# A change to a kernel

A Trainium2 kernel in raw Bass. Each change is traced through the code before it is run; then its result is given, and at the end why.

## The inputs

From the reference program:

~~~python
D_MODEL = 1024
BATCH = 1
SEQ = 1024
DEPTH = 2
DEC_BATCH = 8
DEC_SEQ = 16
PAST_LEN = 256
CHUNK = 64
Q_BLOCK = 128
HEAD_DIM = 64
FOX_HEADS = 4
FOX_DIM = FOX_HEADS * HEAD_DIM
FORGET_BIAS_INIT = 3.0
MLA_HEADS = 8
MLA_NOPE = 64
MLA_ROPE = 32
MLA_V = 64
MLA_Q_RANK = 256
MLA_KV_RANK = 128
MLA_DIM = MLA_HEADS * MLA_V
ROPE_THETA = 10000.0
SWA_HEADS = 4
SWA_KV_HEADS = 2
SWA_DIM = SWA_HEADS * HEAD_DIM
WINDOW = 128
WINDOW_CHUNKS = WINDOW // CHUNK
REL_BUCKETS = 32
REL_MAX_DIST = 128
D_MIX = FOX_DIM + MLA_DIM + SWA_DIM
D_FF = 4 * D_MODEL
SPLIT_SIZES = (FOX_DIM, FOX_DIM, FOX_DIM, FOX_HEADS,
               MLA_Q_RANK, MLA_KV_RANK, MLA_ROPE,
               SWA_DIM, SWA_KV_HEADS * HEAD_DIM, SWA_KV_HEADS * HEAD_DIM)
D_IN = sum(SPLIT_SIZES)
NEG_INF = -1e30
EPS = 1e-6
kernel_name = 'hybrid_fox_mla_swa_stream_step'
_drawn_inputs = setup_inputs
def setup_inputs(seed: int = 0) -> dict:
    key = jax.random.key(seed)
    ks = jax.random.split(key, 23)
    nrm = lambda k, shape, scale=1.0: scale * jax.random.normal(k, shape, jnp.float32)
    swa_len = min(WINDOW, PAST_LEN)
    return {
        'x_prompt': nrm(ks[0], (BATCH, SEQ, D_MODEL)),
        'x_sample': nrm(ks[1], (DEC_BATCH, DEC_SEQ, D_MODEL)),
        'cache_fox_k': nrm(ks[2], (DEPTH, DEC_BATCH, PAST_LEN, FOX_HEADS, HEAD_DIM)),
        'cache_fox_v': nrm(ks[3], (DEPTH, DEC_BATCH, PAST_LEN, FOX_HEADS, HEAD_DIM)),
        'cache_fox_logf': jax.nn.log_sigmoid(FORGET_BIAS_INIT + nrm(ks[4], (DEPTH, DEC_BATCH, PAST_LEN, FOX_HEADS))),
        'cache_mla_ckv': nrm(ks[5], (DEPTH, DEC_BATCH, PAST_LEN, MLA_KV_RANK)),
        'cache_mla_krope': nrm(ks[6], (DEPTH, DEC_BATCH, PAST_LEN, MLA_ROPE)),
        'cache_swa_k': nrm(ks[7], (DEPTH, DEC_BATCH, swa_len, SWA_KV_HEADS, HEAD_DIM)),
        'cache_swa_v': nrm(ks[8], (DEPTH, DEC_BATCH, swa_len, SWA_KV_HEADS, HEAD_DIM)),
        'w_in': nrm(ks[9], (DEPTH, D_MODEL, D_IN), D_MODEL ** -0.5),
        'b_forget': FORGET_BIAS_INIT + nrm(ks[10], (DEPTH, FOX_HEADS), 0.5),
        'g_q_a': 1.0 + nrm(ks[11], (DEPTH, MLA_Q_RANK), 0.05),
        'w_uq': nrm(ks[12], (DEPTH, MLA_Q_RANK, MLA_HEADS * (MLA_NOPE + MLA_ROPE)), MLA_Q_RANK ** -0.5),
        'g_kv_a': 1.0 + nrm(ks[13], (DEPTH, MLA_KV_RANK), 0.05),
        'w_ukv': nrm(ks[14], (DEPTH, MLA_KV_RANK, MLA_HEADS * (MLA_NOPE + MLA_V)), MLA_KV_RANK ** -0.5),
        'swa_sinks': nrm(ks[15], (DEPTH, SWA_HEADS), 0.5),
        'w_out': nrm(ks[16], (DEPTH, D_MIX, D_MODEL), D_MIX ** -0.5),
        'g_attn': 1.0 + nrm(ks[17], (DEPTH, D_MODEL), 0.05),
        'g_mlp': 1.0 + nrm(ks[18], (DEPTH, D_MODEL), 0.05),
        'w_up': nrm(ks[19], (DEPTH, D_MODEL, D_FF), D_MODEL ** -0.5),
        'w_down': nrm(ks[20], (DEPTH, D_FF, D_MODEL), D_FF ** -0.5),
        'rel_bias': nrm(ks[21], (REL_BUCKETS, SWA_HEADS), 0.5),
        'g_final': 1.0 + nrm(ks[22], (D_MODEL,), 0.05),
    }
def setup_inputs(seed=0):
    import zlib
    import numpy as np
    out = dict(_drawn_inputs(seed))
    spreads = {}
    factors = {'g_q_a': 8.0, 'swa_sinks': 38.98}
    for name, (base, spread) in spreads.items():
        noise = np.random.default_rng([zlib.crc32(name.encode()), seed]).standard_normal(out[name].shape)
        drawn = base * np.exp(spread * noise) if base else spread * noise
        out[name] = __import__('jax').numpy.asarray(drawn.astype(out[name].dtype))
    for name, factor in factors.items():
        out[name] = (out[name] * factor).astype(out[name].dtype)
    return out
~~~

## The kernel

This version passes the check below. Parts that the changes do not touch are left out, as marked.

~~~python
from contextlib import ExitStack
import concourse.bass as bass
from concourse import mybir
ALU = mybir.AluOpType
ACT = mybir.ActivationFunctionType
AX_X = mybir.AxisListType.X
F32 = mybir.dt.float32
F32R = mybir.dt.float32r
BF16 = mybir.dt.bfloat16
P = 128
D = 1024
DEPTH = 2
NPT = 8
NT = NPT + 1
TOK = NT * P
# ... lines 16 to 18 left out
FOX_H, MLA_H, SWA_H = 4, 8, 4
ROPE, QR, KVR = 32, 256, 128
# ... lines 21 to 47 left out
HEADS = {"fox": FOX_H, "swa": SWA_H, "mla": MLA_H}
# ... lines 49 to 51 left out
def key_tiles(kind, t):
    return list(range(max(0, t - 1), t + 1)) if kind == "swa" else list(range(t + 1))
def head_stride(kind, t):
# ... lines 55 to 57 left out
    return w if kind == "mla" else 256
def score_column(kind, t, g):
    if kind == "fox" and head_stride(kind, t) == 256:
# ... lines 61 to 65 left out
UNITS = []
for _t in range(NPT):
    _fox, _swa = tile_units("fox", _t), tile_units("swa", _t)
# ... lines 69 to 72 left out
    UNITS += _rest + tile_units("mla", _t)
def is_attn(u):
    return UNITS[u][3] > 0
def key_blocks(u):
    return key_tiles(UNITS[u][0], UNITS[u][1])
ATTN, CHUNK0 = {}, {}
_chunks = 0
for _u in range(len(UNITS)):
    if is_attn(_u):
        ATTN[_u] = len(ATTN)
        CHUNK0[_u] = _chunks
        _chunks += (len(key_blocks(_u)) * UNITS[_u][3] + 3) // 4
NATTN, NCHUNK = len(ATTN), _chunks
UNIT_OF = {a: u for u, a in ATTN.items()}
GROUPS = []
for _u in ATTN:
    if UNITS[_u][3] == 1 and UNITS[_u][2] % 2:
        GROUPS[-1].append(_u)
    else:
        GROUPS.append([_u])
GROUP_OF = {_u: g for g, us in enumerate(GROUPS) for _u in us}
TILE_END = [sum(1 for us in GROUPS if UNITS[us[0]][1] <= _t) for _t in range(NPT)]
NPTB = 8
def chunks_of(u):
    blocks = [(g, b) for g in range(UNITS[u][3]) for b in key_blocks(u)]
    return [(CHUNK0[u] + i, blocks[4 * i:4 * i + 4]) for i in range((len(blocks) + 3) // 4)]
def scores_behind(kind, t):
    return max(u for u, unit in enumerate(UNITS) if unit[0] == kind and unit[1] == t) + 1
def group_of_chunk(ch):
    return GROUP_OF[max(u for u in ATTN if CHUNK0[u] <= ch)]
def group_ending(u):
    return GROUP_OF[u] if u in GROUP_OF and GROUPS[GROUP_OF[u]][-1] == u else None
ITEMS = [("mla", s) for s in range(STREAMS)] + [("swa", p) for p in range(4)] + [("fox", p) for p in range(4)]
KINDS = ("mla", "swa", "fox")
FIRST = {kind: ITEMS.index((kind, 0)) for kind in KINDS}
NI = len(ITEMS)
# ... lines 109 to 115 stand in the diff
    def __init__(self, sem, per_layer, before=0):
        self.sem, self.per_layer, self.before = sem, per_layer, before
    def at(self, layer, k):
        return layer * self.per_layer + (k + self.before)
class Chain:
    def __init__(self, eng, steps, layer):
        self.eng, self.steps, self.layer, self.k = eng, steps, layer, 0
    def link(self, ins):
        self.k += 1
        ins.then_inc(self.steps.sem, 1)
        self.eng.wait_ge(self.steps.sem, self.steps.at(self.layer, self.k))
    def close(self):
        assert self.k == self.steps.per_layer, (self.steps.sem, self.k)
def hybrid_step(nc, a, c, o):
    (y_p, y_s, fk_p, fv_p, lf_p, ckv_p, kr_p, sk_p, sv_p, fk_s, fv_s, lf_s, ckv_s, kr_s, sk_s, sv_s) = o
    with ExitStack() as ctx:
        first = 16512
        def at(name, offset, shape, dt=F32):
            return nc.alloc_sbuf_tensor_at(name, shape, dt, offset=first + offset)
        RING = 0
        RAW = RING + NSLOT * 8192
        HT = RAW + 2 * 4096
        Z = HT + 2 * KC * TOK * 4
        PERSIST = Z + 76800
        END = 229344 - first
        w_hi = [at(f"w_hi{i}", RING + i * 8192, [P, 1024], F32R) for i in range(NSLOT)]
        w_lo = [at(f"w_lo{i}", RING + i * 8192 + 4096, [P, 1024], F32R) for i in range(NSLOT)]
        raw = [at(f"w_raw{i}", RAW + i * 4096, [P, 1024]) for i in range(2)]
        hT_hi = at("hT_hi", HT, [P, 2, KC, 512], F32R)
        hTs_hi = at("hTs_hi", HT + 32768, [P, KC, P], F32R)
        hT_lo = at("hT_lo", HT + 36864, [P, 2, KC, 512], F32R)
        hTs_lo = at("hTs_lo", HT + 69632, [P, KC, P], F32R)
# ... lines 148 to 164 left out
        one = keep("one", [P, 1])
# ... lines 166 to 175 left out
        rinv = keep("rinv", [P, 4, 8])
# ... lines 177 to 181 left out
        NRM = Z + 41472
        LATT = NRM + 20480
        qkTf = at("qkTf", Z, [P, 4, TOK])
        Vf = at("Vf", Z + 18432, [P, NT, 256])
        qkTs = at("qkTs", Z + 27648, [P, 3, TOK])
# ... lines 187 to 237 left out
        pbuf = [at(f"pbuf{i}", RING + i * 4096 if i < 3 else NRM, [P, NPT * P]) for i in range(4)]
# ... lines 239 to 251 left out
        qzf = [at(f"qzf{i}", (RING + 47104, HT + 71296)[i], [P, FOX_H, P]) for i in range(2)]
        qzs = [at(f"qzs{i}", NRM + 8192 + i * 2048, [P, SWA_H, P]) for i in range(2)]
# ... lines 254 to 292 left out
        def signal(name, per_layer, before=0):
            return Signal(ctx.enter_context(nc.semaphore(name)), per_layer, before)
# ... lines 295 to 307 left out
        stg_tp = signal("stg_transposed", 18)
        stg_ev = signal("stg_transposed_copied", 18)
        stg_out = [signal(f"stg_out{i}", 16 * n) for i, n in enumerate((6, 5))]
        cs_in = signal("cos_sin_in", 0)
        small_in = signal("biases_in", 16 * 10)
        gains_in = signal("latent_gains_in", 16 * 4)
        tables_in = signal("wukv_bias_in", 16 * 4)
        qmask_in = signal("mla_query_mask_in", 16 * NPT)
        prep_out = signal("prep_out", 16 * 10)
        latss = signal("lat_msq_done", 18)
        latrs = signal("lat_rstd_done", 1)
        lat_ok = signal("lat_normalised", NT)
        kr_ok = signal("kr_rotated", 1)
        lf_neg = signal("forget_neg_abs", 1)
        lf_ln = signal("forget_ln", 1)
        lf_ok = signal("logf_done", 1)
        lat_tp = signal("lat_transposed", NT)
        lat_ev = signal("lat_copied", NT)
        kpe_ev = signal("kpe_copied", NT)
        lb_ok = signal("lb_done", NPT)
        nb_mm = signal("nb_product", NPT)
        nb_ok = signal("nb_done", NPT)
        kv_mm = signal("kv_product", 24)
        kv_dve = signal("kv_copied_dve", 12)
        kv_act = signal("kv_copied_act", 12)
        sc_mm = signal("scores_ready", len(UNITS))
        sm_done = signal("probs_ready", len(UNITS))
        max_done = signal("max_done", NATTN)
        qz_ok = signal("padded_queries_copied", 2 * NPT)
        has_waited = signal("dve_has_waited", 0)
        rope_ok = signal("q_rotated", NT)
        pt_mm = signal("probs_transposed", NCHUNK)
# ... lines 340 to 345 stand in the diff
        cache_in = {"mla": signal("cache_mla_in", 16 * (3 + STREAMS)), "swa": signal("cache_swa_in", 16 * 10),
                    "fox": signal("cache_fox_in", 16 * 5)}
        st_q = signal("stream_queries", 2)
        st_act = signal("stream_masks_act", 2)
        wk_mm = signal("wuk_transposed", 1)
        wk_ev = signal("wuk_copied", 1)
        ql_mm = signal("q_latent_product", 1)
        ql_ev = signal("q_latent_copied", 1)
        skt_mm = signal("cache_keys_transposed", NI)
        skt_ev = signal("cache_keysT_copied", NI)
        ssc = signal("stream_scores_ready", NI)
        smax = signal("stream_max_done", NI)
        sexp = signal("stream_probs_ready", NI)
        snorm = signal("stream_probs_normalised", NI)
        spt = signal("stream_probs_transposed", NI)
        spt_ev = signal("stream_probsT_copied", NI)
        spv = signal("stream_values_product", NI)
        acc_ev = signal("stream_out_copied", 3)
        ol_mm = signal("stream_latent_out_product", 1)
        mixin_in = [signal(f"mixin_in{i}", 16 * 2) for i in range(4)]
        x_in = [signal(f"x_in{t}", 32, before=16) for t in range(NT)]
        g2_in = signal("g2_in", 16)
        m_hi = signal("mixT_hi", NT)
        m_lo = signal("mixT_lo", NT)
        out_mm = signal("out_product", 18)
        out_ev = signal("out_added", 18)
        ss2, rs2, h2, tp2, hi2, lo2 = [signal(n, NT) for n in
                                       ("msq2_done", "rstd2_done", "h2_done", "h2_transposed", "hT2_hi", "hT2_lo")]
        xm_out = [signal(f"x_mid_out{i}", 16 * n) for i, n in enumerate((2, NT - 2))]
        bf_ok = signal("hT_copied", 4)
        t1f_ok, t2f_ok, t1_hi, t1_lo, t2_hi, t2_lo, t34f = [
            signal(n, 4) for n in ("T1_formed", "T2_formed", "T1_hi", "T1_lo", "T2_hi", "T2_lo", "T3_T4_formed")]
# ... lines 378 to 398 left out
        dve_chain = signal("dve_chain", DVE_CHAIN)
# ... lines 400 to 440 left out
        gF_view = a["g_final"].rearrange("(o d) -> o d", o=1).broadcast_to([P, D])
# ... lines 442 to 467 left out
        def _(sp):
# ... lines 469 to 478 left out
            for l in range(DEPTH):
# ... lines 480 to 488 left out
                load(g1_bc[:], a["g_attn"][l].unsqueeze(0).broadcast_to([P, D]), g1_in)
# ... lines 490 to 504 left out
                load(b_bc[:], a["b_forget"][l].unsqueeze(0).broadcast_to([P, FOX_H]), small_in)
                load(sink_bc[:], a["swa_sinks"][l].unsqueeze(0).broadcast_to([P, SWA_H]), small_in)
                for r in range(P // NEW):
                    h = r % SWA_H
                    load(sink_rows[r * NEW:(r + 1) * NEW, :],
                         a["swa_sinks"][l][h:h + 1].unsqueeze(0).broadcast_to([NEW, 1]), small_in)
# ... lines 511 to 513 left out
                load(gq_bc[:], a["g_q_a"][l].unsqueeze(0).broadcast_to([P, QR]), gains_in)
                load(gkv_bc[:], a["g_kv_a"][l].unsqueeze(0).broadcast_to([P, KVR]), gains_in)
# ... lines 516 to 519 left out
                load(kTm[QK_M:QK_X], c["mask_mla_k"].unsqueeze(1).broadcast_to([NPT, MLA_H, NPT * P]), tables_in)
                def query_mask(t):
                    load(qTm[t % 2][QK_M:QK_X], c["mask_mla_q"][t].unsqueeze(1).broadcast_to([NPT, MLA_H, P]), qmask_in)
# ... lines 523 to 549 left out
                for s in range(STREAMS):
                    load(ckv_c[:, s], a["cache_mla_ckv"][l, s].rearrange("(a p) d -> p a d", p=P), cache_in["mla"])
                load(kr_c[:].rearrange("p s a d -> p (s a) d"),
                     a["cache_mla_krope"][l].rearrange("s (a p) d -> p (s a) d", p=P), cache_in["mla"])
                load(lf_c[:].rearrange("p s a h -> p (s a) h"),
                     a["cache_fox_logf"][l].rearrange("s (a p) h -> p (s a) h", p=P), cache_in["mla"])
                load(winM_f[:], c["mask_window"], cache_in["mla"])
                for dst, src in ((sk_c, "cache_swa_k"), (sv_c, "cache_swa_v")):
                    load(dst[:], a[src][l].rearrange("s p h d -> p s (h d)"), cache_in["swa"])
                sp.wait_ge(sc_mm.sem, sc_mm.at(l, len(UNITS)))
                load(fk_c[:].rearrange("p s a n -> p (s a) n"),
                     a["cache_fox_k"][l].rearrange("s (a p) h d -> p (s a) (h d)", p=P), cache_in["fox"])
                sp.wait_ge(o_ev.sem, o_ev.at(l, len(GROUPS)))
                load(mix_d[NPT - 1], omixT[(NPT - 1) % 2][:].rearrange("p k n -> p (k n)"), mix_out[(NPT - 1) % 2])
                for half in range(2):
                    for h in range(SWA_H):
                        r0 = 64 * half + NEW * h
                        load(bias_rows[r0:r0 + NEW, :],
                             bass.AP(skew_h, h * 384 + 127, [[SWA_H * 384 - 1, NEW], [1, 144]]), cache_in["swa"])
                load(triU[:], c["tri"], cache_in["fox"])
                load(triN[:], c["tri_new"], cache_in["fox"])
                load(maskF_f[:], c["mask_fox_new"], cache_in["fox"])
                load(fv_c[:].rearrange("p s a n -> p (s a) n"),
                     a["cache_fox_v"][l].rearrange("s (a p) h d -> p (s a) (h d)", p=P), cache_in["fox"])
# ... lines 574 to 582 left out
                sp.wait_ge(spv.sem, spv.at(l, NI))
# ... lines 584 to 597 left out
                load(g2_bc[:], a["g_mlp"][l].unsqueeze(0).broadcast_to([P, D]), g2_in)
# ... lines 599 to 732 left out
        def _(pool):
# ... lines 734 to 739 left out
            for l in range(DEPTH):
                chain = Chain(pool, pool_chain, l)
                def rsqrt(dst, ms, done):
                    chain.link(nc.gpsimd.tensor_tensor(dst, ms, epsc[:, 0:dst.shape[-1]], ALU.add))
# ... lines 744 to 760 left out
                    if i not in DVE_LO:
                        lo(i, i % NSLOT, 2 * SLABS_IN[i // 4][1])
                pool.wait_ge(latss.sem, latss.at(l, 18))
                rsqrt(lat_rs[:].rearrange("p t e -> p (t e)"), lat_ms[:].rearrange("p t e -> p (t e)"), latrs)
                pool.wait_ge(lf_ok.sem, lf_ok.at(l, 1))
                pool.wait_ge(z_mm.sem, z_mm.at(l, 36))
                for t in range(NPT):
                    if t >= 2:
                        pool.wait_ge(nb_mm.sem, nb_mm.at(l, t - 1))
                    nc.gpsimd.tensor_tensor(lb[t % 2][:], logf[:, t, :].unsqueeze(2).broadcast_to([P, FOX_H, P]),
                                            minus8[:].unsqueeze(2).broadcast_to([P, FOX_H, P]),
                                            ALU.mult).then_inc(lb_ok.sem, 1)
                def pad_zeros(bufs, other):
                    for buf in bufs:
                        for r in range(2):
                            nc.gpsimd.memset(buf[64 * r:64 * r + 64, other(1 - r), :], 0.0)
                def pad_queries(dst, src, planes, t):
                    for r in range(2):
                        rows = slice(64 * r, 64 * r + 64)
                        last = nc.gpsimd.tensor_copy(dst[t % 2][rows, planes(r), :], src[rows, 0:2, toks[t]])
                    last.then_inc(qz_ok.sem, 1)
                def fox_planes(r):
                    return slice(r, FOX_H, 2)
                def swa_planes(r):
                    return slice(2 * r, 2 * r + 2)
                pool.wait_ge(nb_mm.sem, nb_mm.at(l, NPT))
                pool.wait_ge(lat_ok.sem, lat_ok.at(l, NT))
                pad_zeros(qzf, fox_planes)
                pool.wait_ge(stg_ev.sem, stg_ev.at(l, 2 * NT))
                pad_queries(qzf, qkTf, fox_planes, 0)
                pad_queries(qzf, qkTf, fox_planes, 1)
                pool.wait_ge(lat_ev.sem, lat_ev.at(l, NT))
                pool.wait_ge(prep_out.sem, prep_out.at(l, 16 * 10))
# ... lines 794 to 804 stand in the diff
                    i = u - 4
                    cols = quarter(i)
                    pool.wait_ge(t1_hi.sem, t1_hi.at(l, i + 1))
                    nc.gpsimd.tensor_tensor(hT_lo[:, 1, 0:4, cols], t1f[:], hT_hi[:, 1, 0:4, cols],
                                            ALU.subtract).then_inc(t1_lo.sem, 1)
                    pool.wait_ge(t2f_ok.sem, t2f_ok.at(l, i + 1))
                    nc.gpsimd.tensor_tensor(Bf[:, 0:4, cols], T2f[:, :, cols], Bf[:, 0:4, cols], ALU.subtract)
                    nc.gpsimd.tensor_tensor(Bf[:, 4:8, cols], Bf[:, 4:8, cols], T2f[:, :, cols],
                                            ALU.subtract).then_inc(t34f.sem, 1)
                def up_low(T, o):
                    pool.wait_ge(up_hi.sem, up_hi.at(T, o + 1))
                    nc.gpsimd.tensor_tensor(wq_lo[o % 4][:], up_source(o)[:], wq_hi[o % 4][:],
                                            ALU.subtract).then_inc(up_lo.sem, 1)
                def down_low(T, o):
                    pool.wait_ge(b_hi.sem, b_hi.at(T, o + 1))
                    k = B_SLOT[o]
                    nc.gpsimd.tensor_tensor(wq_lo[k][:], down_b_source(o)[:], wq_hi[k][:],
                                            ALU.subtract).then_inc(b_lo.sem, 1)
                def down_sums_12(T, s):
                    W = 2 * NS * l + NS + s
                    for q in (0, 1):
                        pool.wait_ge(wr_in[q].sem, wr_in[q].at(W, 16))
                    nc.gpsimd.tensor_tensor(bsum[0][:], rq[1][:], rq[0][:], ALU.subtract).then_inc(b_form.sem, 1)
                    pool.wait_ge(wr_in[3].sem, wr_in[3].at(W, 16))
                    pool.wait_ge(b_form.sem, b_form.at(T, 1))
                    nc.gpsimd.tensor_tensor(bsum[1][:], rq[3][:], bsum[0][:], ALU.subtract).then_inc(b_form.sem, 1)
                def down_sum_3(T):
                    pool.wait_ge(b_lo.sem, b_lo.at(T, 4))
                    pool.wait_ge(b_form.sem, b_form.at(T, 2))
                    nc.gpsimd.tensor_tensor(bsum[0][:], rq[3][:], rq[1][:], ALU.subtract).then_inc(b_form.sem, 1)
                def down_sum_4(T, s):
                    pool.wait_ge(b_lo.sem, b_lo.at(T, 3))
                    pool.wait_ge(wr_in[2].sem, wr_in[2].at(2 * NS * l + NS + s, 16))
# ... lines 838 to 880 left out
                chain.close()
# ... lines 882 to 889 left out
        def _(act):
# ... lines 891 to 895 left out
            for l in range(DEPTH):
                chain = Chain(act, act_chain, l)
# ... lines 898 to 981 left out
                for s in range(1, 4):
# ... lines 983 to 986 left out
                    for t in range(NT):
# ... lines 988 to 999 left out
                        if s == 3 and t == 5:
                            act.wait_ge(lf_neg.sem, lf_neg.at(l, 1))
                            chain.link(nc.scalar.activation(ff_l[:], ff_l[:], ACT.Exp))
                            nc.scalar.activation(ff_l[:], ff_l[:], ACT.Ln, bias=one[:, 0:1]).then_inc(lf_ln.sem, 1)
                for t in range(NT):
                    act.wait_ge(lat_ev.sem, lat_ev.at(l, t + 1))
                    src = bank(t % 2)[64:96, 384:512]
                    if t < NPT:
                        nc.scalar.copy(kTm[64:96, :, toks[t]], src.unsqueeze(1).broadcast_to([ROPE, MLA_H, P])
# ... lines 1009 to 1014 left out
                for i in range(len(UNITS) + LAG):
                    if i >= LAG_T and i - LAG_T < len(UNITS) and is_attn(i - LAG_T):
# ... lines 1017 to 1023 left out
                    if i < len(UNITS):
                        kind, t, h0, heads = UNITS[i]
                        S = bank(2 * (i % 2), 2)
                        if kind == "q1":
                            act.wait_ge(sc_mm.sem, sc_mm.at(l, i + 1))
                            nc.scalar.copy(qtok[:].rearrange("p (b g) d -> p b (g d)", b=2),
                                           S.rearrange("p (b n) -> p b n", b=2)[:, :, 0:384]).then_inc(sm_done.sem, 1)
                        elif kind == "q2":
                            act.wait_ge(sc_mm.sem, sc_mm.at(l, i + 1))
                            nc.scalar.mul(qTm[t % 2][0:QK_M], S[0:QK_M, :].rearrange("p (h n) -> p h n", h=MLA_H),
                                          -SCALE_M if t < NPT else 1.0).then_inc(sm_done.sem, 1)
                        else:
                            n = ATTN[i]
                            w = len(key_blocks(i)) * P
                            act.wait_ge(max_done.sem, max_done.at(l, n + 1))
                            if kind == "swa":
                                nc.scalar.activation(es[:, n % 4, 0:heads], es[:, n % 4, 0:heads], ACT.Exp)
                            for g in range(heads):
                                probs = pbuf[n % 4][:, g * w:(g + 1) * w]
                                c0 = score_column(kind, t, g)
                                last = nc.scalar.activation(
                                    probs, S[:, c0:c0 + w] if kind == "mla" else probs, ACT.Exp,
                                    bias=negm[:, n % 4, g:g + 1], scale=-1.0, accum_out=den[:, n % 4, g:g + 1])
                            last.then_inc(sm_done.sem, 1)
                    if i == len(UNITS) + 2:
# ... lines 1049 to 1051 left out
                    if i >= LAG and group_ending(i - LAG) is not None:
                        n = group_ending(i - LAG)
                        kind, t, h0, _ = UNITS[GROUPS[n][0]]
                        pairs = sum(UNITS[u][3] for u in GROUPS[n]) // 2
# ... lines 1056 to 1058 left out
                        c0 = {"fox": 0, "mla": 2, "swa": 6}[kind] + h0 // 2
# ... lines 1060 to 1067 left out
                act.wait_ge(cache_in["mla"].sem, cache_in["mla"].at(l, cache_in["mla"].per_layer))
                nc.scalar.copy(winM[:], winM_f[:]).then_inc(st_act.sem, 1)
                for i in range(NI + 3):
                    if i == 1:
                        act.wait_ge(st_q.sem, st_q.at(l, 1))
                    if i == FIRST["fox"]:
                        act.wait_ge(cache_in["fox"].sem, cache_in["fox"].at(l, cache_in["fox"].per_layer))
# ... lines 1075 to 1081 left out
                    if i < NI:
# ... lines 1083 to 1086 left out
                        if ITEMS[i][0] == "fox":
                            nc.scalar.copy(kc[:], kt).then_inc(skt_ev.sem, 1)
                        elif ITEMS[i][0] == "swa":
# ... lines 1090 to 1093 left out
                    if 1 <= i <= NI:
# ... lines 1095 to 1097 left out
                        w = 256 if kind == "swa" else 384
                        probs = pbufS[n % 3][:, 0:w]
                        act.wait_ge(smax.sem, smax.at(l, n + 1))
                        if kind == "swa":
                            nc.scalar.activation(es[c4], sink_rows[:, 0:1], ACT.Exp, bias=negm[c4])
                        nc.scalar.activation(probs, probs if kind == "swa" else bank(2 + n % 2)[:, 0:w], ACT.Exp,
                                             bias=negm[c4],
                                             scale={"fox": SCALE64, "swa": 1.0, "mla": SCALE_M}[kind],
                                             accum_out=den[c4]).then_inc(sexp.sem, 1)
                    if i == NI + 1:
                        act.wait_ge(st_q.sem, st_q.at(l, 2))
                        mix_high(0)
                    if i >= 3 and (i - 3 == NI - 1 or ITEMS[i - 3][0] != ITEMS[i - 2][0]):
                        act.wait_ge(spv.sem, spv.at(l, i - 2))
                        kind = ITEMS[i - 3][0]
                        if kind == "swa":
                            act.wait_ge(ol_mm.sem, ol_mm.at(l, 1))
                            nc.scalar.copy(mixTs[:, 2:6, :], bank(7).rearrange("p (k n) -> p k n", k=4))
                        if kind == "fox":
                            hi(PC_IN + 3, (PC_IN + 3) % NSLOT, 1024, [])
                            mix_high(1)
                        if kind == "mla":
# ... lines 1120 to 1122 left out
                        else:
                            for h in range(4):
                                src_half, dst_half = (h % 2, h % 2) if kind == "fox" else (h // 2, h % 2)
                                acc = bank(6 + h // 2) if kind == "fox" else bank(6)
                                last = nc.scalar.copy(
                                    mixTs[64 * dst_half:64 * dst_half + 64, h // 2 + (0 if kind == "fox" else 6), :]
# ... lines 1129 to 1160 left out
                def down_a_high(T, o, freed):
# ... lines 1162 to 1165 left out
                    raws, high, _ = down_a(o)
# ... lines 1167 to 1281 left out
                chain.close()
# ... lines 1283 to 1289 left out
        def _(dve):
# ... lines 1291 to 1293 left out
            nc.vector.tensor_copy(relbb[:], relb[:].unsqueeze(2).broadcast_to([32, SWA_H, P])).then_inc(pro_tab.sem, 1)
            def last_norm(n):
# ... lines 1296 to 1299 left out
                nc.vector.scalar_tensor_tensor(x[:, t, :], x[:, t, :], rstd[:, t:t + 1], gF_bc[:], ALU.mult,
                                               ALU.mult).then_inc(fin["yF_dve"].sem, 1)
            for l in range(DEPTH):
                chain = Chain(dve, dve_chain, l)
                def scale_row(t, src, g, dst, rs, done):
                    dve.wait_ge(rs.sem, rs.at(l, t + 1))
                    nc.vector.scalar_tensor_tensor(dst, src, rstd[:, t:t + 1], g, ALU.mult,
                                                   ALU.mult).then_inc(done.sem, 1)
# ... lines 1308 to 1318 left out
                def stg_copy(m):
                    dve.wait_ge(stg_tp.sem, stg_tp.at(l, m + 1))
                    src = bank(6 + m % 2).rearrange("p (k n) -> p k n", k=4)
                    if m < NT:
                        nc.vector.tensor_copy(qkTf[:, :, toks[m]], src).then_inc(stg_ev.sem, 1)
                    else:
                        nc.vector.tensor_copy(qkTs[:, :, toks[m - NT]], src[:, 0:3, :]).then_inc(stg_ev.sem, 1)
# ... lines 1326 to 1347 left out
                b4 = b_bc[:].unsqueeze(1).broadcast_to([P, NT, FOX_H])
                chain.link(nc.vector.tensor_scalar(nsink[:], sink_bc[:], -1.0, None, ALU.mult))
                chain.link(nc.vector.tensor_tensor(ff_t[:], ffz[:], b4, ALU.add))
                chain.link(nc.vector.tensor_scalar(ff_l[:], ff_t[:], -1.0, None, ALU.mult))
# ... lines 1352 to 1355 left out
                nc.vector.tensor_tensor(krt[:, 0], x1, sin, ALU.mult)
                chain.link(nc.vector.tensor_tensor(krt[:, 1], x2, sin, ALU.mult))
                nc.vector.tensor_tensor(x1, x1, cos, ALU.mult)
                chain.link(nc.vector.tensor_tensor(x2, x2, cos, ALU.mult))
# ... lines 1360 to 1365 left out
                for t in range(NT):
                    nc.vector.scalar_tensor_tensor(zc[:, t, 0:QR], zc[:, t, 0:QR], lat_rs[:, t, 0:1], gq_bc[:],
                                                   ALU.mult, ALU.mult)
                    nc.vector.scalar_tensor_tensor(zc[:, t, QR:QR + KVR], zc[:, t, QR:QR + KVR], lat_rs[:, t, 1:2],
                                                   gkv_bc[:], ALU.mult, ALU.mult).then_inc(lat_ok.sem, 1)
                    if t in (2, 5, 8):
                        if t == 5:
                            dve.wait_ge(lf_ln.sem, lf_ln.at(l, 1))
                            chain.link(nc.vector.tensor_scalar(ff_t[:], ff_t[:], 0.0, None, ALU.min))
                            nc.vector.tensor_tensor(logf[:], ff_t[:], ff_l[:], ALU.subtract).then_inc(lf_ok.sem, 1)
                        stg_copy(NT + 6 + t // 3)
                for t in range(NT):
# ... lines 1378 to 1381 left out
                    if t < NPT:
                        dve.wait_ge(nb_mm.sem, nb_mm.at(l, t + 1))
                        src = bank(2 + t % 2).rearrange("p (h n) -> p h n", h=FOX_H)
                        if t == 0:
                            nc.vector.tensor_copy(nb8[:, :, toks[0]], src).then_inc(nb_ok.sem, 1)
                        else:
                            dve.wait_ge(nb_ok.sem, nb_ok.at(l, t))
                            carry = nb8[:, :, t * P - 1:t * P].broadcast_to([P, FOX_H, P])
                            nc.vector.tensor_tensor(nb8[:, :, toks[t]], src, carry, ALU.add).then_inc(nb_ok.sem, 1)
                for n in range(0, 24, 2):
                    dve.wait_ge(kv_mm.sem, kv_mm.at(l, n + 1))
                    copy_kv(nc.vector.tensor_copy, n).then_inc(kv_dve.sem, 1)
                dve.wait_ge(nb_ok.sem, nb_ok.at(l, NPT))
                dve.wait_ge(prep_out.sem, prep_out.at(l, 16 * 10))
                for i in range(2):
                    dve.wait_ge(stg_out[i].sem, stg_out[i].at(l, stg_out[i].per_layer))
                dve.wait_ge(tables_in.sem, tables_in.at(l, tables_in.per_layer))
                chain.link(nc.vector.tensor_tensor(bias8[:], bias8[:], band[:].unsqueeze(1).broadcast_to([P, SWA_H, 256]),
                                                   ALU.add))
                for i in range(len(UNITS) + LAG):
                    if i >= LAG_T and i - LAG_T < len(UNITS) and is_attn(i - LAG_T):
                        for ch, blocks in chunks_of(i - LAG_T):
                            if ch % 2 == 0:
                                dve.wait_ge(pt_mm.sem, pt_mm.at(l, ch + 1))
                                if ch >= NPTB:
                                    dve.wait_ge(pv_mm.sem, pv_mm.at(l, group_of_chunk(ch - NPTB) + 1))
                                w = len(blocks) * P
                                nc.vector.tensor_copy(ptb[ch % NPTB][:, 0:w], bank(4)[:, 0:w]).then_inc(pt_dve.sem, 1)
                    if LAG_N <= i < len(UNITS) + LAG_N and is_attn(i - LAG_N):
                        u = i - LAG_N
                        kind, t, h0, heads = UNITS[u]
                        n, w = ATTN[u], len(key_blocks(u)) * P
                        sums, inv = den[:, n % 4, 0:heads], rinv[:, n % 4, 0:heads]
# ... lines 1415 to 1425 stand in the diff
                        if kind == "q1":
                            dve.wait_ge(sm_done.sem, sm_done.at(l, i + 1))
                            q1, q2 = qtok[:, :, HD:HD + 16], qtok[:, :, HD + 16:HD + 32]
                            cos = cs[:, t, 0, :].unsqueeze(1).broadcast_to([P, MLA_H, 16])
                            sin = cs[:, t, 1, :].unsqueeze(1).broadcast_to([P, MLA_H, 16])
                            nc.vector.tensor_tensor(ropet[:, 0], q1, sin, ALU.mult)
                            chain.link(nc.vector.tensor_tensor(ropet[:, 1], q2, sin, ALU.mult))
                            nc.vector.tensor_tensor(q1, q1, cos, ALU.mult)
                            chain.link(nc.vector.tensor_tensor(q2, q2, cos, ALU.mult))
                            nc.vector.tensor_tensor(q1, q1, ropet[:, 1], ALU.subtract)
                            nc.vector.tensor_tensor(q2, q2, ropet[:, 0], ALU.add).then_inc(rope_ok.sem, 1)
                        elif kind != "q2":
                            n = ATTN[i]
                            w, stride = len(key_blocks(i)) * P, head_stride(kind, t)
                            nm = negm[:, n % 4, 0:heads]
                            dve.wait_ge(sc_mm.sem, sc_mm.at(l, i + 1))
                            if n >= 4:
                                dve.wait_ge(pt_mm.sem, pt_mm.at(l, chunks_of(UNIT_OF[n - 4])[-1][0] + 1))
                            if kind == "mla":
                                scores = S[:, 0:heads * stride].rearrange("p (g n) -> p g n", g=heads)[:, :, 0:w]
                                nc.vector.tensor_reduce(nm, scores, AX_X, ALU.min).then_inc(max_done.sem, 1)
                            else:
                                dve.sem_inc(has_waited.sem, 1)
                                for g in range(heads):
                                    h, c0 = h0 + g, score_column(kind, t, g)
                                    table = nb8[:, h, 0:w] if kind == "fox" else bias8[:, h, 256 - w:256]
                                    last = nc.vector.tensor_tensor_reduce(
                                        pbuf[n % 4][:, g * w:(g + 1) * w], S[:, c0:c0 + w], table,
                                        -SCALE64, 3e38 if kind == "fox" else nsink[:, h:h + 1], ALU.add, ALU.min,
                                        negm[:, n % 4, g:g + 1])
                                if kind == "fox":
                                    last.then_inc(max_done.sem, 1)
                                else:
                                    chain.link(last)
                                    nc.vector.tensor_tensor(es[:, n % 4, 0:heads], nm, nsink[:, h0:h0 + heads],
# ... lines 1461 to 1464 left out
                def prepare(i):
# ... lines 1466 to 1471 left out
                    if i == 4:
                        chain.link(nc.vector.memset(qbds[:], 0.0))
                    if i == 5:
                        dve.wait_ge(cache_in["mla"].sem, cache_in["mla"].at(l, cache_in["mla"].per_layer))
                        for e in range(2):
                            nc.vector.tensor_scalar(lb8[:, e], logf[:, NPT, :].unsqueeze(2)
                                                    .broadcast_to([P, FOX_H, NEW]), -8.0, None, ALU.mult)
                            nc.vector.tensor_scalar(lbs[:, e], lf_c[:, :, e, :].unsqueeze(3)
                                                    .broadcast_to([P, STREAMS, FOX_H, NEW]), -8.0, None, ALU.mult)
                    if i in (6, 7):
                        for h in (0, 1) if i == 6 else (2, 3):
                            r, g = h % 2, h // 2
                            rows = slice(64 * r, 64 * r + 64)
                            nc.vector.tensor_copy(qbdf[rows, g, :, h, :],
                                                  qkTf[rows, g, new].rearrange("p (s q) -> p s q", s=STREAMS))
                            rows = slice(64 * g, 64 * g + 64)
                            last = nc.vector.tensor_copy(qbds[rows, :, h, :],
                                                         qkTs[rows, r, new].rearrange("p (s q) -> p s q", s=STREAMS))
# ... lines 1490 to 1495 left out
                for i in range(NI + 3):
                    prepare(i)
                    if 2 <= i < NI + 2:
# ... lines 1499 to 1501 left out
                        w = 256 if kind == "swa" else 384
                        dve.wait_ge(sexp.sem, sexp.at(l, n + 1))
                        if kind == "swa":
                            chain.link(nc.vector.tensor_tensor(den[c4], den[c4], es[c4], ALU.add))
                        chain.link(nc.vector.reciprocal(rinv[c4], den[c4]))
                        nc.vector.tensor_scalar(pbufS[n % 3][:, 0:w], pbufS[n % 3][:, 0:w], rinv[c4], None,
                                                ALU.mult).then_inc(snorm.sem, 1)
                    if 1 <= i <= NI:
# ... lines 1510 to 1516 left out
                        if kind == "swa" and p == 0:
                            dve.wait_ge(cache_in["swa"].sem, cache_in["swa"].at(l, cache_in["swa"].per_layer))
                            nc.vector.tensor_copy(tabS[:, :, 0:128],
                                                  bias_rows[:, 0:128].unsqueeze(1).broadcast_to([P, 4, 128]))
# ... lines 1521 to 1524 left out
                            chain.link(last)
                        if kind == "swa":
                            dve.sem_inc(has_waited.sem, 1)
                            chain.link(nc.vector.tensor_tensor_reduce(
                                pbufS[n % 3][:, 0:256], S[:, 0:256], tabS[:, p, :], SCALE64, sink_rows[:, 0:1],
                                ALU.add, ALU.max, mx[c4]))
                        else:
                            chain.link(nc.vector.tensor_reduce(mx[c4], S[:, 0:384], AX_X, ALU.max))
                        nc.vector.tensor_scalar(negm[c4], mx[c4],
                                                {"fox": -SCALE64, "swa": -1.0, "mla": -SCALE_M}[kind], None,
                                                ALU.mult).then_inc(smax.sem, 1)
                    if 2 <= i < NI + 2:
                        n = i - 2
                        w = 256 if ITEMS[n][0] == "swa" else 384
# ... lines 1539 to 1609 left out
                def square(buf):
                    nc.vector.scalar_tensor_tensor(buf[:], buf[:], 0.0, buf[:], ALU.max, ALU.mult).then_inc(up_a.sem, 1)
# ... lines 1612 to 1720 left out
                chain.close()
# ... lines 1722 to 1724 left out
        def _(pe):
# ... lines 1726 to 1737 left out
            for l in range(DEPTH):
# ... lines 1739 to 1826 left out
                def scores(u):
                    kind, t, h0, heads = UNITS[u]
                    S = bank(2 * (u % 2), 2)
                    if u >= 2 and is_attn(u - 2) and UNITS[u - 2][0] != "mla":
                        pe.wait_ge(max_done.sem, max_done.at(l, ATTN[u - 2] + 1))
                    elif u >= 2:
                        pe.wait_ge(sm_done.sem, sm_done.at(l, u - 1))
                    if kind == "q1":
# ... lines 1835 to 1838 left out
                        last.then_inc(sc_mm.sem, 1)
                        return
                    if kind == "q2":
# ... lines 1842 to 1844 left out
                        last.then_inc(sc_mm.sem, 1)
                        return
                    blocks = key_blocks(u)
                    k0, w = blocks[0] * P, len(blocks) * P
                    if kind == "mla" and h0 == 0:
                        pe.wait_ge(qmask_in.sem, qmask_in.at(l, 16 * (t + 1)))
                        pe.wait_ge(sm_done.sem, sm_done.at(l, UNITS.index(("q2", t, 0, 0)) + 1))
                    if kind == "fox" and h0 == 0:
                        pe.wait_ge(qz_ok.sem, qz_ok.at(l, t + 1 if t < 2 else 2 * t + 1))
                    if kind == "swa" and h0 == 0:
                        pe.wait_ge(qz_ok.sem, qz_ok.at(l, t + 3 if t < 2 else 2 * t + 2))
                    for g in range(heads):
                        h, s0 = h0 + g, score_column(kind, t, g)
                        if kind == "fox":
                            q, keys, mask = qzf[t % 2][:, h, :], qkTf[:, 2 + h // 2, :], cmaskB
                        elif kind == "swa":
                            q, keys, mask = qzs[t % 2][:, h, :], qkTs[:, 2, :], None
# ... lines 1862 to 1870 left out
                    last.then_inc(sc_mm.sem, 1)
                def wuk_transposes():
                    pe.wait_ge(sm_done.sem, sm_done.at(l, len(UNITS)))
# ... lines 1874 to 1883 left out
                def probs_transposes(u):
                    n = ATTN[u]
                    pe.wait_ge(norm_ok.sem, norm_ok.at(l, n + 1))
                    tiles = key_blocks(u)
                    for ch, blocks in chunks_of(u):
# ... lines 1889 to 1891 left out
                        for i, (g, b) in enumerate(blocks):
                            c0 = (g * len(tiles) + b - tiles[0]) * P
                            last = pe.transpose(bank(4 + ch % 2)[:, i * P:(i + 1) * P], pbuf[n % 4][:, c0:c0 + P],
                                                identF[:])
                        last.then_inc(pt_mm.sem, 1)
                def values(n):
                    kind, t, h0, _ = UNITS[GROUPS[n][0]]
                    if n >= 2:
                        pe.wait_ge(o_ev.sem, o_ev.at(l, n - 1))
                    heads = [(u, g) for u in GROUPS[n] for g in range(UNITS[u][3])]
                    tiles = key_tiles(kind, t)
                    for ch, _ in chunks_of(GROUPS[n][-1])[-2:]:
                        done = pt_act if ch % 2 else pt_dve
                        pe.wait_ge(done.sem, done.at(l, ch // 2 + 1))
                    for k in range(0, len(heads), 2):
                        for b in tiles:
                            for r in range(2):
                                u, g = heads[k + r]
                                h = UNITS[u][2] + g
                                ch, i = divmod(g * len(tiles) + b - tiles[0], 4)
                                vals = {"fox": Vf, "swa": Vs, "mla": Vm}[kind]
                                vh = h // 2 if kind == "swa" else h
# ... lines 1914 to 1918 left out
                for i in range(len(UNITS) + LAG):
                    if i >= LAG_T and i - LAG_T < len(UNITS) and is_attn(i - LAG_T):
                        probs_transposes(i - LAG_T)
                    if i < len(UNITS):
                        scores(i)
                    if i == len(UNITS) + 2:
                        wuk_transposes()
                    if i == len(UNITS) + 3:
# ... lines 1927 to 1930 left out
                def cache_transposes(i):
# ... lines 1932 to 1937 left out
                    if kind == "fox":
# ... lines 1939 to 1944 left out
                    elif kind == "swa":
# ... lines 1946 to 1953 left out
                def stream_scores(i):
# ... lines 1955 to 1964 left out
                    if i == FIRST["swa"]:
                        pe.wait_ge(st_q.sem, st_q.at(l, 2))
                    if i == FIRST["fox"]:
# ... lines 1968 to 1970 left out
                    if kind == "fox":
# ... lines 1972 to 1976 left out
                        for c in range(2):
                            for cached in (True, False):
                                for e in range(2):
# ... lines 1980 to 1983 left out
                                    else:
                                        last = add(S[rows, 256:384], q, qkTf[:, 2 + c, new], stop=(c == 1))
                    elif kind == "swa":
                        for cached in (True, False):
                            for e in range(2):
# ... lines 1989 to 1992 left out
                                else:
                                    last = add(S[rows, 128:256], q, qkTs[:, 2, new], stop=True)
# ... lines 1995 to 2004 left out
                def stream_transposes(i):
# ... lines 2006 to 2008 left out
                    for k in range(2 if ITEMS[i][0] == "swa" else 3):
# ... lines 2010 to 2012 left out
                def stream_values(i):
# ... lines 2014 to 2018 left out
                    for e in range(1 if kind == "mla" else 2):
                        s = p if kind == "mla" else 2 * p + e
                        for c in range(2 if kind == "fox" else 1):
                            if kind == "fox":
# ... lines 2023 to 2025 left out
                            elif kind == "swa":
# ... lines 2027 to 2031 left out
                            for k, v in enumerate(vs):
                                rhs = pt[:, k, :] if kind == "mla" else pt[:, k, 64 * e:64 * e + 64]
# ... lines 2034 to 2042 left out
                for i in range(NI + 3):
                    if i < NI:
                        cache_transposes(i)
                    if 1 <= i <= NI:
                        stream_scores(i - 1)
                    if 2 <= i <= NI + 1:
# ... lines 2049 to 2051 left out
                    if i == FIRST["fox"] + 1:
# ... lines 2053 to 2222 left out
def shape_constants():
# ... lines 2224 to 2254 left out
    inv = f32(10000.0) ** (f32(-2.0) * np.arange(16, dtype=f32) / f32(ROPE))
    angle = pos.astype(f32)[:, :, None] * inv.astype(f32)
    tables["cos_sin"] = np.stack([np.cos(angle), np.sin(angle)], axis=2).astype(f32)
    return tables
def kernel(**inputs):
# ... lines 2260 to 2264 left out
    for name in _INS:
        arr = _np.ascontiguousarray(inputs[name])
        arrays[f"in_{name}_dram"] = arr
        ins[name] = nc.dram_tensor(f"in_{name}_dram", arr.shape, mybir.dt.from_np(arr.dtype), kind="ExternalInput").ap()
    for name, arr in shape_constants().items():
# ... lines 2270 to 2277 left out
~~~

## The check

Each version is built for the chip and then run in the instruction-level simulator with its race detector on. The run must end, and the outputs must be finite and agree with the reference within bounds. A version can fail by a data race, a semaphore race, a deadlock, NaN or inf, wrong values, a read of memory that it has not written, or a refusal by the build. The simulator fills memory that was never written with NaN and refuses most reads of bytes that still belong to an earlier tile.

## Change 1, to the kernel above

~~~diff
--- before.py
+++ after.py
@@ -109,7 +109,7 @@
 NFOX_SWA_END = max(n for n, u in UNIT_OF.items() if UNITS[u][0] != "mla") + 1
 NSWA = sum(1 for u in ATTN if UNITS[u][0] == "swa")
 ACT_CHAIN, POOL_CHAIN = 1, 2 * NT + 1
-DVE_CHAIN = 9 + 2 * NT + (NATTN + 2 * NSWA) + (2 * NI + 4)
+DVE_CHAIN = 9 + 2 * NT + 2 * NSWA + (2 * NI + 4)
 SCALE64 = HD ** -0.5
 SCALE_M = QK_M ** -0.5
 class Signal:
@@ -340,6 +340,7 @@
         pt_dve = signal("probsT_copied_dve", (NCHUNK + 1) // 2)
         pt_act = signal("probsT_copied_act", NCHUNK // 2)
         norm_ok = signal("probs_normalised", NATTN)
+        inv_ok = signal("sums_inverted", NATTN)
         pv_mm = signal("values_product", len(GROUPS))
         o_ev = signal("heads_out_done", len(GROUPS))
         mix_out = [signal(f"mix_out{i}", 16 * NPT // 2) for i in range(2)]
@@ -794,11 +795,21 @@
                 pad_zeros(qzs, swa_planes)
                 pad_queries(qzs, qkTs, swa_planes, 0)
                 pad_queries(qzs, qkTs, swa_planes, 1)
-                for t in range(2, NPT):
-                    pool.wait_ge(sc_mm.sem, sc_mm.at(l, scores_behind("fox", t - 2)))
-                    pad_queries(qzf, qkTf, fox_planes, t)
-                    pool.wait_ge(sc_mm.sem, sc_mm.at(l, scores_behind("swa", t - 2)))
-                    pad_queries(qzs, qkTs, swa_planes, t)
+                pool.wait_ge(qz_ok.sem, qz_ok.at(l, 4))
+                for u, n in ATTN.items():
+                    kind, t, _, heads = UNITS[u]
+                    w = len(key_blocks(u)) * P
+                    pool.wait_ge(inv_ok.sem, inv_ok.at(l, n + 1))
+                    probs = pbuf[n % 4][:, 0:heads * w].rearrange("p (g n) -> p g n", g=heads)
+                    nc.gpsimd.tensor_tensor(probs, probs, rinv[:, n % 4, 0:heads].unsqueeze(2).broadcast_to([P, heads, w]),
+                                            ALU.mult).then_inc(norm_ok.sem, 1)
+                    if kind != "mla" and t + 2 < NPT and u + 1 == scores_behind(kind, t):
+                        pool.wait_ge(norm_ok.sem, norm_ok.at(l, n + 1))
+                        if kind == "fox":
+                            pad_queries(qzf, qkTf, fox_planes, t + 2)
+                        else:
+                            pad_queries(qzs, qkTs, swa_planes, t + 2)
+                        pool.wait_ge(qz_ok.sem, qz_ok.at(l, 2 * t + (5 if kind == "fox" else 6)))
                 for i in range(PC_IN, MLP0):
                     lo(i, i % NSLOT, 1024)
                 def t_rows(u):
@@ -1415,11 +1426,7 @@
                         dve.wait_ge(sm_done.sem, sm_done.at(l, u + 1))
                         if kind == "swa":
                             chain.link(nc.vector.tensor_tensor(sums, sums, es[:, n % 4, 0:heads], ALU.add))
-                        chain.link(nc.vector.reciprocal(inv, sums))
-                        for g in range(heads):
-                            probs = pbuf[n % 4][:, g * w:(g + 1) * w]
-                            last = nc.vector.tensor_scalar(probs, probs, inv[:, g:g + 1], None, ALU.mult)
-                        last.then_inc(norm_ok.sem, 1)
+                        nc.vector.reciprocal(inv, sums).then_inc(inv_ok.sem, 1)
                     if i < len(UNITS):
                         kind, t, h0, heads = UNITS[i]
                         S = bank(2 * (i % 2), 2)
~~~

### Trace

1. The diff, hunk by hunk.
 - `DVE_CHAIN` loses one `NATTN` term.
 - A new semaphore `inv_ok`, `NATTN` per layer.
 - Pool: the `for t in range(2, NPT)` query copies and their `sc_mm` waits go. A loop over `ATTN` replaces them: it multiplies `pbuf[n % 4]` by `rinv[:, n % 4]`, increments `norm_ok`, and copies queries into `qzf`/`qzs` after certain units.
 - DVE: the linked reciprocal and the per-head multiplies go; one reciprocal now increments `inv_ok`.

2. Does the chain count still close? Previously each attention unit had one link on the reciprocal, giving `NATTN`. Each swa unit had two more: the addition of `es` to `sums`, and `chain.link(last)` in the max step. The reciprocal's link is gone and the two swa links remain, so `2 * NSWA` fits. `chain.close()` holds.

3. Are the new operands legal? `probs` is a view of `pbuf`, `[P, 1024]` F32 in SBUF. `rinv` is `[P, 4, 8]` in SBUF. No PSUM operand appears, so the rule that GpSimd cannot reach PSUM is respected. Heads sit at `g * w`, the same packing that ACT writes and PE reads. With 8 mla heads at t = 0, 8 * 128 = 1024 columns; at t = 7, one head is 1024. A broadcast second operand is the form already used for `lb`. For one head the view is `[P, 1, w]` against `[P, 1, 1]` broadcast, which is valid.

4. Who writes what Pool reads? `pool.wait_ge(inv_ok.sem, inv_ok.at(l, n + 1))` is met by reciprocal n. Ahead of it DVE ran `dve.wait_ge(sm_done.sem, sm_done.at(l, u + 1))`, and `sm_done` is on the last ACT exp. So both `rinv` and the exponentials are complete. For swa the addition into `sums` is linked, hence finished before the reciprocal reads it. The Trainium skill's vector page warns that its drain does not make a same-engine read-after-write safe; here the link supplies the wait, and no later DVE instruction in this block reads `inv`.

5. Is a `rinv`, `den` or `pbuf` slot reused too early? Take n = 0 and n = 4. Before the max of n = 4, DVE waits `pt_mm` for the last chunk of n = 0. PE raised that after `pe.wait_ge(norm_ok.sem, norm_ok.at(l, 1))`, raised by Pool's multiply on completion, itself behind reciprocal 0. Thus by DVE's max 4 the Pool read of `rinv` slot 0, the in-place write of `pbuf[0]` and reciprocal 0's read of `den` are all over. ACT writes slot 0 only after `max_done` 5. The same chain holds for n = 40 against 44, and for mla too since the wait stands ahead of `if kind == "mla"`. Removing the reciprocal's link is covered by this route.

6. What of the stream phase, where DVE writes `rinv[c4]` at i = 2? It waits `sexp`, which follows `smax`, made from stream scores. PE issues those after its whole attention loop, including a `norm_ok` wait for every unit. The last Pool reads of `rinv` are therefore ordered before. The hidden score wait is named by `ssc`; its line is left out.

7. Do the query copies still wait for PE's reads? The old wait was `sc_mm.at(l, scores_behind("fox", t - 2))`. Now the copy for t + 2 comes after the unit with `u + 1 == scores_behind(kind, t)`. Its `inv_ok` follows `sm_done`, then `max_done`, then `sc_mm` of u + 1, which is the same value. PE's matmuls complete in program order, so earlier heads are done. The buffers `qzf[(t + 2) % 2]` match tile t's. The memset planes `(1 - r)` and copied planes `r` are disjoint.

8. Are the counts right? The first four copies give `qz_ok` 4. For t = 0, fox gives 5 and swa 6: `2 * t + 5`, `2 * t + 6`. For t = 5: 15 and 16, the per-layer total 16. PE needs `2 * t' + 1` with t' = 2, namely 5, and 6 for swa. This requires the last fox unit of a tile to precede the swa end of that tile. Were swa to end first, its copy would reach 5 while Pool waits for 6, a hang.

9. Is fox before swa? `UNITS` is built in lines 69 to 72, left out. The printed pieces show `_fox, _swa` taken in that order and `_rest + tile_units("mla", _t)`. `GROUPS[-1].append(_u)` wants each odd single fox head right after its even partner in `ATTN`, which still allows swa between pairs. PE's thresholds, fox `2t + 1` and swa `2t + 2`, fit fox first. Tiles do not overlap, since mla units of t close the tile. No printed line contradicts the order, though none proves it.

10. Does Pool's new position in the pipeline make a cycle? For `scores` of fox t = 2, PE needs the normalised end of fox 0. Between the two lie swa 0, q2, mla 0 and all of tile 1, more units than a lag of a few; DVE reaches the reciprocal of fox 0 long before. Pool's next wait, `inv_ok` n + 1, depends on scores n, whose query tile was copied at least one tile earlier. PE's `probs_transposes` wait `norm_ok` n, which Pool delivers in order. Before the loop Pool waits only on projection-stage signals. The `lo` calls after the loop come later than before; their printed users lie in the stream phase or after.

11. Are the Pool self-waits sound? `norm_ok` is incremented only by Pool, `inv_ok` only by DVE, each in unit order. The Trainium skill's GPSIMD page says consecutive Pool instructions are not a barrier between cores; here each partition's data is used only on that partition, and the waits around the copies are additional. One more semaphore is allocated; the total cannot be formed.

12. Weighing. The riskiest new access is Pool's in-place multiply of `pbuf[n % 4]` with `rinv[:, n % 4]`; `inv_ok` closes it ahead and `norm_ok` through `pt_mm` closes it behind. The remaining doubt is the unit order of step 9, which would show as a hang. The arithmetic is the same product. The forecast is a pass.

Verdict before the run: it passes the check (chance of passing: 82 in 100).

### Result

The version passed the check. It also gave the right result on a Trainium2 chip.

## Why change 1 passed

A near version failed with a data race:

~~~text
RaceCondition: Serialization hazard (Pool instruction with Q7 core 0 reading SBUF partitions 64-79 then Pool instruction with Q7 core 4 reading SBUF partitions 64-79): the earlier instruction is Pool instruction #61 and engine Pool is only synchronized with Pool instructions through #51 when the current instruction issues; two Q7 cores both reading, or both writing, the same 16 SBUF partitions at the same time can corrupt data and hang the Pool engine (seen on trn2 hardware). Make the Pool engine wait for the earlier instruction's completion before it issues the current one.
Earlier instruction:
[cut]
~~~

From that version to this one:

~~~diff
--- before.py
+++ after.py
@@ -796,4 +796,5 @@
                 pad_queries(qzs, qkTs, swa_planes, 0)
                 pad_queries(qzs, qkTs, swa_planes, 1)
+                pool.wait_ge(qz_ok.sem, qz_ok.at(l, 4))
                 for u, n in ATTN.items():
                     kind, t, _, heads = UNITS[u]
@@ -804,8 +805,10 @@
                                             ALU.mult).then_inc(norm_ok.sem, 1)
                     if kind != "mla" and t + 2 < NPT and u + 1 == scores_behind(kind, t):
+                        pool.wait_ge(norm_ok.sem, norm_ok.at(l, n + 1))
                         if kind == "fox":
                             pad_queries(qzf, qkTf, fox_planes, t + 2)
                         else:
                             pad_queries(qzs, qkTs, swa_planes, t + 2)
+                        pool.wait_ge(qz_ok.sem, qz_ok.at(l, 2 * t + (5 if kind == "fox" else 6)))
                 for i in range(PC_IN, MLP0):
                     lo(i, i % NSLOT, 1024)
~~~

The easiest break is on Pool itself. `pad_queries` copies `src[rows, 0:2, toks[t]]` with `rows = slice(64 * r, 64 * r + 64)`, so for r = 1 the operands start at partition 64 and Q7 core 0 serves partitions 64-79. The new multiply on `pbuf[n % 4]` starts at partition 0, so core 4 serves those same partitions. The message states the rule: two Q7 cores both reading, or both writing, the same 16 partitions can corrupt data and hang Pool, unless Pool waits for the earlier instruction's completion. Different buffers do not help.

Three added waits keep the two shapes apart. `pool.wait_ge(qz_ok.sem, qz_ok.at(l, 4))` stands between the first four copies and the first multiply. `pool.wait_ge(norm_ok.sem, norm_ok.at(l, n + 1))` finishes a multiply before the copies. The `qz_ok` wait at `2 * t + 5` or `2 * t + 6` finishes the copies before the next multiply. The near version lacked exactly these. Its message has core 0 read first and core 4 second, that is a copy followed by a full-partition instruction: likely the last `pad_queries(qzs, qkTs, swa_planes, 1)` and the first multiply. At the first multiply the `inv_ok` wait orders Pool behind DVE, but not behind the last of its own copies: the message has Pool synchronized only through #51, short of #61.

The trace in hindsight. The forecast was right, but the real risk was not closed. Steps 4, 5 and 7 settled data flow between engines; step 12 named the `pbuf` multiply as riskiest and gave `inv_ok` and `norm_ok` through `pt_mm`, which do not separate Q7 cores. Step 11 is false where it says "the waits around the copies are additional"; that each partition's data is used only on that partition is true, but it does not settle which Q7 cores touch those partitions. The copies at partition 64 put core 0 on partitions 64-79, which core 4 serves in the multiply; the near version's run shows that the waits cannot all be left out. Step 9 rested on left-out lines and stayed open; the pass settles that the run does not hang on the unit order. Step 6 rested in part on a left-out line.

To carry over. When work added to Pool mixes operands over all 128 partitions with operands that start at partition 64, check that Pool waits for the earlier instruction's completion at each switch, even where the buffers differ.
